# Output projection of the GLA mixer: a fifth contraction pair moved to the sum-of-blocks product, with the transposed activations laid out anew

A Trainium2 kernel in Tile, reviewed for correctness before it was run.

## The reference

~~~python
import math
import jax, jax.numpy as jnp
from jax import lax
import numpy as np
D_MODEL = 2048
BATCH = 1
SEQ = 256
DEPTH = 1
CHUNK = 64
N_MIXERS = 2
EPS = 1e-6
GLA_HEADS = 4
GLA_KEY_WIDTH = D_MODEL // 2
GLA_VAL_WIDTH = D_MODEL
GLA_DK = GLA_KEY_WIDTH // GLA_HEADS
GLA_DV = GLA_VAL_WIDTH // GLA_HEADS
GLA_GATE_RANK = 16
GLA_GATE_TEMP = 16.0
GLA_IN_WIDTH = 2 * GLA_KEY_WIDTH + 2 * GLA_VAL_WIDTH + GLA_GATE_RANK
S5_WIDTH = D_MODEL // 2
S5_GROUP = 16
S5_GROUPS = S5_WIDTH // S5_GROUP
S5_STATE = 64
S5_DT_MIN = 1e-3
S5_DT_MAX = 1e-1
S5_EIG_CLIP = -1e-4
MLP_HIDDEN = 4 * D_MODEL
kernel_name = "hybrid_gla_s5_stream_block"
def _rmsnorm(x, g):
    xf = x.astype(jnp.float32)
    y = xf * lax.rsqrt(jnp.mean(xf * xf, axis=-1, keepdims=True) + EPS)
    return (y * g.astype(jnp.float32)).astype(x.dtype)
def _gla_mixer(h, w_in, w_gate_up, b_gate, o_norm, w_out):
    bsz, seq, _ = h.shape
    nc = seq // CHUNK
    proj = h @ w_in
    q, k, v, r, g_low = jnp.split(
        proj,
        [GLA_KEY_WIDTH, 2 * GLA_KEY_WIDTH, 2 * GLA_KEY_WIDTH + GLA_VAL_WIDTH,
         2 * GLA_KEY_WIDTH + 2 * GLA_VAL_WIDTH], axis=-1)
    log_a = jax.nn.log_sigmoid((g_low @ w_gate_up + b_gate).astype(jnp.float32)) / GLA_GATE_TEMP
    def to_chunks(t, dh):
        return t.reshape(bsz, nc, CHUNK, GLA_HEADS, dh).transpose(1, 0, 3, 2, 4).astype(jnp.float32)
    qc = to_chunks(q, GLA_DK) * (GLA_DK ** -0.5)
    kc = to_chunks(k, GLA_DK)
    vc = to_chunks(v, GLA_DV)
    ac = to_chunks(log_a, GLA_DK)
    cum = jnp.cumsum(ac, axis=3)
    total = cum[:, :, :, -1:, :]
    k_dec = kc * jnp.exp(total - cum)
    chunk_decay = jnp.exp(total[:, :, :, 0, :])
    def step(state, xs):
        q_c, k_c, v_c, d_c = xs
        state = d_c[..., None] * state + jnp.einsum('bhck,bhcv->bhkv', k_c, v_c)
        return state, jnp.einsum('bhck,bhkv->bhcv', q_c, state)
    s0 = jnp.zeros((bsz, GLA_HEADS, GLA_DK, GLA_DV), jnp.float32)
    _, o = lax.scan(step, s0, (qc, k_dec, vc, chunk_decay))
    o = o * lax.rsqrt(jnp.mean(o * o, axis=-1, keepdims=True) + EPS) * o_norm.astype(jnp.float32)
    o = o.transpose(1, 0, 3, 2, 4).reshape(bsz, seq, GLA_VAL_WIDTH).astype(h.dtype)
    return (o * jax.nn.silu(r)) @ w_out
def _s5_mixer(h, w_in, lam_re, lam_im, log_dt, b_re, b_im, c_re, c_im, d_skip, w_out):
    bsz, seq, _ = h.shape
    u = (h @ w_in).astype(jnp.float32)
    ug = u.reshape(bsz, seq, S5_GROUPS, S5_GROUP)
    lr = jnp.minimum(lam_re.astype(jnp.float32), S5_EIG_CLIP)
    li = lam_im.astype(jnp.float32)
    dt = jnp.exp(log_dt.astype(jnp.float32))[:, None]
    mag = jnp.exp(lr * dt)
    ang = li * dt
    ab_re = mag * jnp.cos(ang)
    ab_im = mag * jnp.sin(ang)
    den = lr * lr + li * li
    nr = ab_re - 1.0
    f_re = (nr * lr + ab_im * li) / den
    f_im = (ab_im * lr - nr * li) / den
    br = b_re.astype(jnp.float32)
    bi = b_im.astype(jnp.float32)
    bb_re = f_re[..., None] * br - f_im[..., None] * bi
    bb_im = f_re[..., None] * bi + f_im[..., None] * br
    bu_re = jnp.einsum('gnc,blgc->blgn', bb_re, ug)
    bu_im = jnp.einsum('gnc,blgc->blgn', bb_im, ug)
    a_re = jnp.broadcast_to(ab_re, bu_re.shape)
    a_im = jnp.broadcast_to(ab_im, bu_im.shape)
    def combine(e1, e2):
        a1r, a1i, b1r, b1i = e1
        a2r, a2i, b2r, b2i = e2
        return (a2r * a1r - a2i * a1i,
                a2r * a1i + a2i * a1r,
                a2r * b1r - a2i * b1i + b2r,
                a2r * b1i + a2i * b1r + b2i)
    _, _, x_re, x_im = lax.associative_scan(combine, (a_re, a_im, bu_re, bu_im), axis=1)
    y = (jnp.einsum('gcn,blgn->blgc', c_re.astype(jnp.float32), x_re)
         - jnp.einsum('gcn,blgn->blgc', c_im.astype(jnp.float32), x_im))
    y = y.reshape(bsz, seq, S5_WIDTH) + d_skip.astype(jnp.float32) * u
    y = jax.nn.gelu(y).astype(h.dtype)
    val, gate = jnp.split(y @ w_out, 2, axis=-1)
    return val * jax.nn.sigmoid(gate)
def _sq_relu_mlp(h, w_up, w_down):
    a = jax.nn.relu(h @ w_up)
    return (a * a) @ w_down
def setup_inputs(seed: int = 0) -> dict:
    key = jax.random.key(seed)
    ks = jax.random.split(key, 24)
    n_gla = len(range(0, DEPTH, N_MIXERS))
    n_s5 = len(range(1, DEPTH, N_MIXERS))
    res_scale = (2 * DEPTH) ** -0.5
    def nrm(k, shape, scale):
        return jax.random.normal(k, shape, jnp.float32) * scale
    def gain(k, shape):
        return 1.0 + 0.02 * jax.random.normal(k, shape, jnp.float32)
    lam_im0 = math.pi * jnp.arange(S5_STATE, dtype=jnp.float32)
    return {
        'x': jax.random.normal(ks[0], (BATCH, SEQ, D_MODEL), jnp.float32),
        'gla_norm': gain(ks[1], (n_gla, D_MODEL)),
        'gla_w_in': nrm(ks[2], (n_gla, D_MODEL, GLA_IN_WIDTH), D_MODEL ** -0.5),
        'gla_w_gate_up': nrm(ks[3], (n_gla, GLA_GATE_RANK, GLA_KEY_WIDTH), GLA_GATE_RANK ** -0.5),
        'gla_b_gate': 1.0 + 0.1 * jax.random.normal(ks[4], (n_gla, GLA_KEY_WIDTH), jnp.float32),
        'gla_o_norm': gain(ks[5], (n_gla, GLA_DV)),
        'gla_w_out': nrm(ks[6], (n_gla, GLA_VAL_WIDTH, D_MODEL), GLA_VAL_WIDTH ** -0.5 * res_scale),
        's5_norm': gain(ks[7], (n_s5, D_MODEL)),
        's5_w_in': nrm(ks[8], (n_s5, D_MODEL, S5_WIDTH), D_MODEL ** -0.5),
        's5_lam_re': -0.5 + 0.01 * jax.random.normal(ks[9], (n_s5, S5_GROUPS, S5_STATE), jnp.float32),
        's5_lam_im': lam_im0 + 0.01 * jax.random.normal(ks[10], (n_s5, S5_GROUPS, S5_STATE), jnp.float32),
        's5_log_dt': jax.random.uniform(ks[11], (n_s5, S5_GROUPS), jnp.float32,
                                        minval=math.log(S5_DT_MIN), maxval=math.log(S5_DT_MAX)),
        's5_b_re': nrm(ks[12], (n_s5, S5_GROUPS, S5_STATE, S5_GROUP), (2 * S5_GROUP) ** -0.5),
        's5_b_im': nrm(ks[13], (n_s5, S5_GROUPS, S5_STATE, S5_GROUP), (2 * S5_GROUP) ** -0.5),
        's5_c_re': nrm(ks[14], (n_s5, S5_GROUPS, S5_GROUP, S5_STATE), (2 * S5_STATE) ** -0.5),
        's5_c_im': nrm(ks[15], (n_s5, S5_GROUPS, S5_GROUP, S5_STATE), (2 * S5_STATE) ** -0.5),
        's5_d': jax.random.normal(ks[16], (n_s5, S5_WIDTH), jnp.float32),
        's5_w_out': nrm(ks[17], (n_s5, S5_WIDTH, 2 * D_MODEL), S5_WIDTH ** -0.5 * res_scale),
        'mlp_norm': gain(ks[18], (DEPTH, D_MODEL)),
        'mlp_w_up': nrm(ks[19], (DEPTH, D_MODEL, MLP_HIDDEN), D_MODEL ** -0.5),
        'mlp_w_down': nrm(ks[20], (DEPTH, MLP_HIDDEN, D_MODEL), MLP_HIDDEN ** -0.5 * res_scale),
        'final_norm': gain(ks[21], (D_MODEL,)),
    }
def reference(x, gla_norm, gla_w_in, gla_w_gate_up, gla_b_gate, gla_o_norm, gla_w_out,
              s5_norm, s5_w_in, s5_lam_re, s5_lam_im, s5_log_dt, s5_b_re, s5_b_im,
              s5_c_re, s5_c_im, s5_d, s5_w_out, mlp_norm, mlp_w_up, mlp_w_down, final_norm):
    h = x
    for i in range(DEPTH):
        j = i // N_MIXERS
        if i % N_MIXERS == 0:
            h = h + _gla_mixer(_rmsnorm(h, gla_norm[j]), gla_w_in[j], gla_w_gate_up[j],
                               gla_b_gate[j], gla_o_norm[j], gla_w_out[j])
        else:
            h = h + _s5_mixer(_rmsnorm(h, s5_norm[j]), s5_w_in[j], s5_lam_re[j], s5_lam_im[j],
                              s5_log_dt[j], s5_b_re[j], s5_b_im[j], s5_c_re[j], s5_c_im[j],
                              s5_d[j], s5_w_out[j])
        h = h + _sq_relu_mlp(_rmsnorm(h, mlp_norm[i]), mlp_w_up[i], mlp_w_down[i])
    return _rmsnorm(h, final_norm)
_drawn_inputs = setup_inputs
def setup_inputs(seed=0):
    import zlib
    import numpy as np
    out = dict(_drawn_inputs(seed))
    spreads = {}
    factors = {'gla_norm': 3.213,
     'gla_b_gate': 2.736,
     'gla_o_norm': 6.637,
     'mlp_norm': 12.239,
     'final_norm': 7.629}
    for name, (base, spread) in spreads.items():
        noise = np.random.default_rng([zlib.crc32(name.encode()), seed]).standard_normal(out[name].shape)
        drawn = base * np.exp(spread * noise) if base else spread * noise
        out[name] = __import__('jax').numpy.asarray(drawn.astype(out[name].dtype))
    for name, factor in factors.items():
        out[name] = (out[name] * factor).astype(out[name].dtype)
    return out
~~~

## The kernel before

This version passed the check below.

Parts that the change does not touch are left out, as marked.

~~~python
from collections import deque
from contextlib import ExitStack, contextmanager
import concourse.bass as bass
import concourse.tile as tile
from concourse import mybir
from concourse._compat import with_exitstack
from concourse.masks import make_identity
F32 = mybir.dt.float32
F32R = mybir.dt.float32r
AF = mybir.ActivationFunctionType
ALU = mybir.AluOpType
P = 128
T = 256
NT = T // P
D = 2048
KT = D // P
HEADS = 4
DK = 256
DV = 512
KEYW = HEADS * DK
RANK = 16
CHUNK = 64
GATE_TEMP = 16.0
HID = 8192
EPS = 1e-6
G = 1024
GT = 512
WMAX = G + RANK
SLOT = 1088
WRAP = 16
ROW = 320
CUT = 12
OFF = 48
EVEN = (5, 6)
MR = 2 * GT
ROUNDS = HID // MR
WARM = 8
FINE = 3
@with_exitstack
def tile_gla_mlp(ctx, tc, x, xt, cols, w_vg, w_in, w_gate, w_out, w_up, w_down, final_norm, out):
    nc = tc.nc
    const = ctx.enter_context(tc.tile_pool(name="const", bufs=1))
    big = ctx.enter_context(tc.tile_pool(name="big", bufs=2))
    mid = ctx.enter_context(tc.tile_pool(name="mid", bufs=1))
    wpool = ctx.enter_context(tc.tile_pool(name="wpool", bufs=5))
    tmp = ctx.enter_context(tc.tile_pool(name="tmp", bufs=2))
    st = ctx.enter_context(tc.tile_pool(name="st", bufs=3))
    psum = ctx.enter_context(tc.tile_pool(name="psum", bufs=1, space=bass.MemoryType.PSUM))
    dram = ctx.enter_context(tc.tile_pool(name="dram", bufs=1, space=bass.MemoryType.DRAM))
    acc_free, aux_free = deque(range(6)), deque([6, 7])
    def psum_bank(i, name="acc"):
        return psum.tile([P, 512], F32, tag=f"b{i}", name=name)
# ... lines 53 to 78 left out
    def slots():
        return [wpool.tile([P, SLOT], F32R, tag=i, name=i) for i in ("hi", "lo")]
# ... lines 81 to 90 left out
    def raw_tile():
        if n_raw[0] is not None:
            n_raw[0] += 1
            if n_raw[0] % 7 == 0:
                return wpool.tile([P, G], F32, tag="more", name="raw", bufs=1)
        return wpool.tile([P, WMAX], F32, tag="raw", name="raw", bufs=6)
    def weights(src, n, pieces=None, room=None, gap=None):
# ... lines 98 to 100 left out
        for s in (slice(*p) for p in loads):
            dst = raw[:, s]
            if len(src.shape) == 3:
                dst = dst.rearrange("p (i c) -> p i c", i=2)
                with ExitStack() as order:
                    if n_raw[0] == 7:
                        order.enter_context(tc.issue_after(last_load[0].ins))
                    last_load[0] = nc.sync.dma_start(out=dst, in_=src)
                between = SLOT - OFF - 2 * GT if gap else 0
                to = [a[:, OFF - between : OFF + 2 * GT + between].rearrange("p (i c) -> p i c", i=2)[:, :, between:] for a in to]
                copy_hi(to[0], dst)
                with ExitStack() as order:
# ... lines 113 to 170 left out
    MADE_OUT = ((1, 1), (1, 6), (2, 1), (2, 6), (3, 1), (3, 6))
    MADE_DOWN = ()
    MADE_AT = (1, 5, 19, 24, 36, 40)
    made = {}
    def make_sums(key, src):
        made[key] = dram.tile([2, P, G], F32, tag=f"made{len(made)}", name="made")
# ... lines 177 to 198 left out
    HALF = [(0, 512), (512, 1024)]
# ... lines 200 to 206 left out
    colt = const.tile([P, 44], F32, name="colt")
# ... lines 208 to 212 left out
    ones = const.tile([P, P], F32, name="ones")
    nc.vector.memset(ones, 1.0)
    warm = aux_bank()
    for _ in range(WARM):
        nc.tensor.matmul(warm[:, :P], ones, ones, start=True, stop=True)
    one = const.tile([P, 1], F32, name="one")
    nc.scalar.copy(one, ones[:, :1])
    ident = const.tile([P, P], F32, name="ident")
    make_identity(nc, ident)
    mhalf = const.tile([P, 33], F32, name="mhalf")[:, :1]
    nc.gpsimd.memset(mhalf, -0.5)
    zz = big.tile([P, 2, 8, T], F32, tag="C", name="zz")
    kab = big.tile([P, 2, 8, T], F32, tag="C", name="kab")
    xs = [
        [
            big.tile([P, n * ROW + 64], F32R, tag=k + i, name="x" + k, bufs=1)[:, OFF : OFF + n * ROW].rearrange("p (k t) -> p k t", t=ROW)
            for i in "hl"
        ]
        for k, n in (("A", CUT), ("E", KT - CUT))
    ]
    def x_row(kt, lo, hi):
        return [a[:, kt - CUT * (kt >= CUT), lo:hi] for a in xs[kt >= CUT]]
    stream_x = lambda kt: x_row(kt, WRAP, WRAP + T)
    xe_gt = mid.tile([P, 4 * T], F32R, tag="ee", name="xe_gt")
    xe = xe_gt[:, : 2 * T].rearrange("p (i k s) -> p i k s", i=2, k=2)
    def plain_x(kt, t):
        return x_row(kt, t * P, (t + 1) * P)
    def row_x(kt, t):
        if kt in EVEN and t == 0:
            return [xe[:, i, EVEN.index(kt)] for i in range(2)]
        return plain_x(kt, t)
    def wrap_input(part, lo, hi):
        h, l = (a[:, lo:hi] for a in xs[part])
        nc.scalar.copy(h[:, :, T : T + WRAP], h[:, :, :WRAP].bitcast(F32))
        nc.vector.tensor_copy(l[:, :, T : T + WRAP], l[:, :, :WRAP].bitcast(F32))
    def from_bank(dst, bank):
        b = bank.rearrange("p (i t) -> p i t", i=2)
        nc.scalar.copy(dst[:, :, WRAP:T], b[:, :, : T - WRAP])
        nc.vector.tensor_copy(dst[:, :, :WRAP], b[:, :, T - WRAP :])
    xv = xt.rearrange("p (kt t) -> p kt t", t=T)
    xr = zz.rearrange("p a b t -> p (a b) t")
    cuts = [(0, 512), (512, 768), (768, WMAX)]
    x_done = [0]
    x_loads = {0: 1, 1: 2, 2: 4, 4: 7, 7: 10, 10: 13, 13: KT}
    def input_tile(kt):
        if kt in x_loads:
            s = slice(x_done[0], x_loads[kt])
            with ExitStack() as order:
                if kt >= 7:
                    order.enter_context(tc.issue_after(last_load[0].ins))
                nc.sync.dma_start(out=xr[:, s, :], in_=xv[:, s, :])
            x_done[0] = x_loads[kt]
        with ExitStack() as order:
            if kt >= FINE:
                order.enter_context(tc.issue_after(last_hi[0].ins))
                order.enter_context(tc.issue_after(last_lo[0].ins))
            split_input(kt)
        pieces = [(0, 256), (256, 512), (512, WMAX)]
        loads = {0: pieces, 1: [(0, 512), (512, WMAX)], 2: [(0, WMAX)]}
        return (loads[kt], pieces) if kt in loads else None
    def split_input(kt):
        if kt == KT - 1:
            wrap_input(0, 0, CUT)
        h, l = x_row(kt, 0, T)
        nc.scalar.activation(h, xr[:, kt, :], AF.Copy, scale=g1(kt))
        nc.vector.scalar_tensor_tensor(l, xr[:, kt, :], g1(kt), h.bitcast(F32), op0=ALU.mult, op1=ALU.subtract)
        if kt in EVEN:
            i = EVEN.index(kt)
            nc.scalar.copy(xe[:, 0, i], h[:, :P].bitcast(F32))
            nc.vector.tensor_copy(xe[:, 1, i], l[:, :P].bitcast(F32))
    h = const.tile([P, NT, D], F32, name="h")
    GR = 64 + RANK
    wgu = mid.tile([GR, KEYW], F32, tag="db", name="wgu")
    wgs = mid.tile([GR, KEYW + 64], F32R, tag="qt", name="wgs")[:, OFF : OFF + KEYW]
    r1 = const.tile([P, NT], F32, name="r1")
    r1k = const.tile([P, NT], F32, name="r1k")
    def clear_gate():
        nc.gpsimd.memset(wgu, 0.0)
        nc.gpsimd.memset(gn, 0.0)
    def load_h(t, half):
        c = slice(half * G, (half + 1) * G)
        with tc.issue_after(last_load[0].ins):
            nc.sync.dma_start(out=h[:, t, c], in_=x[t * P : (t + 1) * P, c])
    def load_gate():
        for p in (0, 32, 64):
            with tc.issue_after(last_load[0].ins):
                nc.sync.dma_start(out=wgu[p : p + RANK, :], in_=w_gate)
    ms1 = st.tile([P, NT], F32, name="ms1")
    def rsqrt(dst, ms):
        nc.gpsimd.tensor_tensor(dst, ms, mhalf, op=ALU.pow)
    def token_ssq(t):
        nc.scalar.activation(
            kab[:, 0].rearrange("p b c -> p (b c)"), h[:, t, :], AF.Square,
            accum_out=ms1[:, t : t + 1],
        )
    def token_rsqrt():
        nc.vector.tensor_scalar(ms1, ms1, 1.0 / D, EPS, op0=ALU.mult, op1=ALU.add)
        for t in range(NT):
            rsqrt(r1[:, t : t + 1], ms1[:, t : t + 1])
        nc.vector.tensor_scalar(r1k, r1, DK ** -0.5, None, op0=ALU.mult)
    def split_gate():
        nc.scalar.copy(wgs, wgu)
        nc.vector.tensor_tensor(wgs[64:GR, :], wgu[64:GR, :], wgs[64:GR, :].bitcast(F32), op=ALU.subtract)
    nothing = lambda: None
    side.extend([clear_gate] + [nothing] * 8 + [load_gate, lambda: load_h(0, 0), lambda: load_h(0, 1)])
    side.extend([lambda: (load_h(1, 0), load_h(1, 1), split_gate())])
    side.extend([lambda: token_ssq(0), lambda: (token_ssq(1), token_rsqrt())])
    vh = big.tile([P, NT, D], F32R, tag="B", name="vh")
    vl = big.tile([P, NT, D], F32R, tag="B", name="vl")
    gn = tmp.tile([P, NT, GR], F32, tag="t512", name="gn", bufs=1)
    def put_v(bank, n, t, c0):
        nc.scalar.activation(vh[:, t, c0 : c0 + n], bank[:, :n], AF.Copy, scale=r1[:, t : t + 1])
        nc.vector.scalar_tensor_tensor(
            vl[:, t, c0 : c0 + n], bank[:, :n], r1[:, t : t + 1],
            vh[:, t, c0 : c0 + n].bitcast(F32), op0=ALU.mult, op1=ALU.subtract,
        )
    acc = natural(plain_x, rows(w_vg, 0, WMAX), WMAX, cuts, ahead=input_tile)
    flush()
    wrap_input(1, 0, KT - CUT)
    for t in range(NT):
        put_v(acc[t][0], 512, t, 0)
        put_v(acc[t][1], 256, t, 512)
        put_v(acc[t][2], 256, t, 768)
        for p in (0, 32, 64):
            nc.scalar.activation(gn[:, t, p : p + RANK], acc[t][2][:, T : T + RANK], AF.Copy, scale=r1[:, t : t + 1])
    gt = xe_gt[:GR, 2 * T : 3 * T]
    db = None
    dq = const.tile([P, 8, 2], F32, name="dq")
    z0, z1 = (zz[:, i].rearrange("p a t -> p (a t)") for i in range(2))
    z1v = zz[:, 1].rearrange("p a (b s) -> p a b s", b=2)
    z0v = zz[:, 0].rearrange("p a (b s) -> p a b s", b=2)
    z0c = zz[:, 0].rearrange("p a (b s) -> p a b s", b=4)
    def turn_gate():
        b = acc_banks(1)[0]
        for t in range(NT):
            nc.tensor.transpose(b[:GR, t * P : (t + 1) * P], gn[:, t, :], ident)
        nc.scalar.copy(gt, b[:GR, :T])
        m = slice(32, 32 + RANK)
        nc.vector.tensor_tensor(gt[m, :], b[m, :T], gt[m, :].bitcast(F32), op=ALU.subtract)
    def gate_logits(i):
        b = acc_banks(1)[0]
        for j in range(2):
            c = 2 * i + j
            nc.tensor.matmul(b[:, j * T : (j + 1) * T], wgs[:, c * P : (c + 1) * P], gt, start=True, stop=True)
        for j in range(2):
            c = 2 * i + j
            o = slice(c * T, (c + 1) * T)
            s = b[:, j * T : (j + 1) * T]
            nc.scalar.activation(z0[:, o], s, AF.Abs, bias=bg(c))
            nc.vector.tensor_scalar(z1[:, o], s, bg(c), 0.0, op0=ALU.add, op1=ALU.min)
    def part(i):
        return slice(i * KEYW, (i + 1) * KEYW), slice(4 * i, 4 * i + 4)
    def gate_exp():
        nc.scalar.activation(z0, z0, AF.Exp, scale=-1.0)
    def gate_ln():
        nc.scalar.activation(z0, z0, AF.Ln, bias=1.0)
    def gate_log(i):
        o, _ = part(i)
        nc.vector.tensor_tensor(z1[:, o], z1[:, o], z0[:, o], op=ALU.subtract)
    def gate_scan(c):
        for lo, hi, before in ((0, P, 0.0), (T - CHUNK, T, 0.0), (P, T - CHUNK, zz[:, 0, c, T - 1 :])):
            nc.vector.tensor_tensor_scan(
                zz[:, 0, c, lo:hi], ones[:, : hi - lo], zz[:, 1, c, lo:hi], before, op0=ALU.mult, op1=ALU.add
            )
    def gate_spans(i):
        _, c = part(i)
        end = z0c[:, c, 1:3, CHUNK - 1 :].to_broadcast([P, 4, 2, P])
        nc.vector.tensor_tensor(z1v[:, c], end, z0v[:, c], op=ALU.subtract)
    def gate_spans_even():
        nonlocal db
        db = mid.tile([P, 8, 2, CHUNK], F32, tag="db", name="db")
        end = z0c[:, :, 0::3, CHUNK - 1 :].to_broadcast([P, 8, 2, CHUNK])
        nc.vector.tensor_tensor(db, end, z0c[:, :, 0::3, :], op=ALU.subtract)
    def gate_decays():
        nc.scalar.activation(z1, z1, AF.Exp, scale=1.0 / GATE_TEMP)
# ... lines 388 to 410 left out
    QW = T + 3 * CHUNK
    qt = mid.tile([P, 8, QW], F32, tag="qt", name="qt")
    def extend_q(c):
        nc.scalar.copy(qt[:, c, T : T + CHUNK], qt[:, c, CHUNK:P])
        nc.vector.tensor_tensor(
            qt[:, c, T + CHUNK :].rearrange("p (b s) -> p b s", b=2),
            qt[:, c, P:T].rearrange("p (b s) -> p b s", b=2),
            dq[:, c, :].unsqueeze(2).to_broadcast([P, 2, CHUNK]),
            op=ALU.mult,
        )
    for half in range(2):
        acc = turned(stream_x, w_in, half * GT, even=())
        for b in range(2):
            c0 = 4 * half + 2 * b
            from_bank(qt[:, c0 : c0 + 2], acc[b])
        side.extend([lambda c=c: extend_q(c) for c in range(4 * half, 4 * half + 4)])
    at = big.tile([P, 2, HEADS, 3 * P + 64], F32R, tag="C", name="at")
    ath, atl = ([at[:, i, hd, OFF : OFF + 3 * P] for hd in range(HEADS)] for i in range(2))
    def scores(hd, banks=None):
        ba, bb = banks or (aux_bank(), aux_bank())
        c0 = 2 * hd
        def mm(o, k, q):
            for c in range(2):
                nc.tensor.matmul(o, kab[:, k[0], c0 + c, k[1] : k[1] + P], q(qt[:, c0 + c]), start=c == 0, stop=c == 1)
        mm(bb[:, P:T], (1, 0), lambda q: q[:, :T].rearrange("p (b s) -> p b s", b=4)[:, 0::3])
        mm(ba[:, CHUNK:T], (0, 0), lambda q: q[:, T:])
        mm(bb[:, :P], (0, P), lambda q: q[:, P:T])
        a_h, a_l = ath[hd], atl[hd]
        first, last = slice(0, CHUNK), slice(CHUNK, P)
        for t, parts, b, src, dst, n in (
            (0, slice(0, P), ba, CHUNK, CHUNK, 3 * CHUNK),
            (0, first, bb, P, 0, CHUNK),
            (1, slice(0, P), bb, 0, T, CHUNK),
            (1, last, bb, T - CHUNK, T + CHUNK, CHUNK),
        ):
            o = slice(dst, dst + n)
            nc.scalar.activation(a_h[parts, o], b[parts, src : src + n], AF.Copy, scale=r1[parts, t : t + 1])
            nc.vector.scalar_tensor_tensor(
                a_l[parts, o], b[parts, src : src + n], r1[parts, t : t + 1], a_h[parts, o].bitcast(F32),
                op0=ALU.mult, op1=ALU.subtract,
            )
        for a in (a_h, a_l):
            nc.gpsimd.memset(a[last, :CHUNK].bitcast(F32), 0.0)
            nc.gpsimd.memset(a[first, T + CHUNK :].bitcast(F32), 0.0)
    def two_scores(hd):
        spare = [psum_bank(i, "aux") for i in list(acc_free)[:2]]
        scores(hd)
        scores(hd + 1, spare)
    side.extend([nothing] * 4 + [lambda: two_scores(0), nothing, lambda: two_scores(2)])
    make_all()
    acc = natural(row_x, rows(w_in, 3 * KEYW), G, HALF, order=even_at(9, 11))
    flush()
    for t in range(NT):
        for c in range(2):
            put_v(acc[t][c], 512, t, G + 512 * c)
    on = big.tile([P, NT, D], F32, tag="C", name="on")
    def attend(hd, t):
        o = aux_bank()
        blocks = [(0, 0)] if t == 0 else [(0, P), (1, T)]
        vs = slice(hd * DV, (hd + 1) * DV)
        n = 0
        for src, lo in blocks:
            a_h, a_l = (a[hd][:, lo : lo + P] for a in (ath, atl))
            for s, v in ((a_h, vh), (a_h, vl), (a_l, vh)):
                halves(o, s, v[:, src, vs], n == 0, n == 3 * len(blocks) - 1)
                n += 1
        ss = st.tile([P, 1], F32, tag="oss", name="oss")
        sq = tmp.tile([P, DV], F32, tag="t512", name="sq", bufs=1)
        nc.scalar.activation(sq, o, AF.Square, scale=r1k[:, t : t + 1], accum_out=ss)
        nc.vector.tensor_scalar(ss, ss, 1.0 / DV, EPS, op0=ALU.mult, op1=ALU.add)
        rs = st.tile([P, 1], F32, tag="ors", name="ors")
        rsqrt(rs, ss)
        nc.vector.tensor_scalar(on[:, t, vs], o, r1k[:, t : t + 1], rs, op0=ALU.mult, op1=ALU.mult)
    side.extend([lambda: None] + [lambda hd=hd, t=t: attend(hd, t) for hd in range(HEADS) for t in range(NT)])
    oth = otl = None
    some = mid.tile([P, 7, 512], F32, tag="qt", name="some")
    def gate_out(acc, c0):
        for c in range(2):
            for t in range(NT):
                lo = c0 + 512 * c
                s = some[:, 2 * c + t]
                nc.scalar.activation(s, acc[t][c], AF.Silu, scale=r1[:, t : t + 1])
                nc.vector.tensor_tensor(on[:, t, lo : lo + 512], on[:, t, lo : lo + 512], s, op=ALU.mult)
    S3, S2, S1, S4, A12, A11, A22, A21 = range(8)
    def form_sums(f, tt):
        tt(f[:, S3], f[:, A21], f[:, A11], ALU.subtract)
        tt(f[:, S2 : S1 + 1], f[:, A22 : A22 + 1].to_broadcast([P, 2, P]), f[:, 0::7], ALU.add)
        tt(f[:, S4], f[:, A12], f[:, S2], ALU.subtract)
    FORMED = (0, 1, 6, 7)
    in_forms = lambda a: a.rearrange("p (f s) -> p f s", f=8)
    raw_forms = [in_forms(some[:, 4:6].rearrange("p a b -> p (a b)")), in_forms(mid.tile([P, G], F32, tag="db", name="form"))]
    def turn_pair(kp, bank, gain, to):
        raw_form = raw_forms[kp % 2]
        for i in range(2):
            s = bank[:, i * T : (i + 1) * T].rearrange("p (t s) -> p t s", t=NT)
            nc.scalar.activation(raw_form[:, A12 + 1 - i :: 2], s, AF.Copy, scale=gain(2 * kp + i))
        form_sums(raw_form, lambda o, x, y, op: nc.vector.tensor_tensor(o, x, y, op=op))
        nc.scalar.copy(to[0], raw_form)
        nc.vector.tensor_tensor(to[1], raw_form, to[0].bitcast(F32), op=ALU.subtract)
    def turn(src, row, gain, q, forms_of=None, banks=None):
        bs = banks or [aux_bank(), aux_bank()]
        for i in range(4):
            kt, b, o = 4 * q + i, bs[i // 2], i % 2 * T
            for t in range(NT):
                newest[0] = nc.tensor.matmul(
                    b[:, o + t * P : o + (t + 1) * P], src[:, t, kt * P : (kt + 1) * P], ident, is_transpose=True,
                    start=i % 2 == t == 0, stop=i % 2 == t == 1, skip_group_check=True,
                ).ins
        for kp in (2 * q, 2 * q + 1):
            if forms_of and kp in FORMED:
                turn_pair(kp, bs[kp - 2 * q], gain, forms_of(kp))
                continue
            for kt in (2 * kp, 2 * kp + 1):
                i = kt - 4 * q
                b, o = bs[i // 2], i % 2 * T
                s = b[:, o : o + T].rearrange("p (t s) -> p t s", t=NT)
                dh, dl = row(kt)
                nc.scalar.activation(dh, s, AF.Copy, scale=gain(kt))
                nc.vector.scalar_tensor_tensor(dl, s, gain(kt), dh.bitcast(F32), op0=ALU.mult, op1=ALU.subtract)
    once_x = lambda kt, t: (plain_x if kt == EVEN[1] else row_x)(kt, t)
    acc = natural(once_x, rows(w_in, 4 * KEYW), G, HALF, order=even_at(0, 6))
    flush()
    gate_out(acc, 0)
    oth, otl = (big.tile([P, KT * T + 192], F32R, tag="B", name="ot" + i) for i in "hl")
    of_pairs = big.tile([P, 4 * G + 64], F32R, tag="C", name="of")[:, OFF:-16].rearrange("p (b i f s) -> p b i f s", b=2, i=2, f=8)
    BOTH = (4, 5)
    def forms_o(kp):
        if kp < 2:
            return [of_pairs[:, kp, i] for i in range(2)]
        c = (12 * T + OFF + 128, OFF)[kp - 6]
        return [in_forms(a[:, c : c + G]) for a in (oth, otl)]
    def place_o(kt):
        e = BOTH[0]
        if kt in BOTH:
            return e * T + 64 + (kt - e) * (T + 64), P + OFF
        return kt * T + (OFF if kt < e else OFF + 128), P
    def row_o(kt, t):
        if kt // 2 in FORMED:
            return [a[:, (A11, A21)[t] - kt % 2] for a in forms_o(kt // 2)]
        o, d = place_o(kt)
        return [a[:, o + t * d : o + t * d + P] for a in (oth, otl)]
    def turned_o(kt):
        o, d = place_o(kt)
        return [a[:, o : o + 2 * d].rearrange("p (t s) -> p t s", t=NT)[:, :, :P] for a in (oth, otl)]
    gain_o = lambda kt: go(kt % 4)
    def turns(src, row, gain, q0):
        return [f for q in (q0, q0 + 1) for f in (nothing, lambda q=q: turn(src, row, gain, q))]
    two = lambda a: a.rearrange("p (f s) -> p f s", f=2)
    out_banks = {}
    def begin_out(g):
        for t in range(NT):
            out_banks[g, t] = bank = psum_bank(out_ids[2 * (g % 2) + t])
            nc.scalar.copy(bank, h[:, t, g * GT : (g + 1) * GT])
    def spare_out(g):
        return [psum_bank(out_ids[2 * (1 - g % 2) + t], "aux") for t in range(NT)]
    side.extend([nothing] * 2 + [lambda: (
        turn(on, turned_o, gain_o, 0, forms_o),
        turn(on, turned_o, gain_o, 1, forms_o, [psum_bank(i, "aux") for i in r_banks[4:]]),
    )])
    side.extend([nothing] * 7 + [lambda: begin_out(0)])
    r_banks = list(acc_free)
    out_ids = r_banks[4:] + r_banks[:4]
    acc = natural(once_x, rows(w_in, 5 * KEYW), G, HALF, order=even_at(3, 5))
    flush()
    gate_out(acc, G)
    hs = const.tile([P, NT, 4], F32, name="hs")
    GROUPS = D // GT
    comb = some[:, 0:3].rearrange("p a b -> p (a b)").rearrange("p (f s) -> p f s", f=6)
    @contextmanager
    def then_mm():
        with ExitStack() as order:
            if last_mm[0]:
                order.enter_context(tc.issue_after(last_mm[0]))
            yield
        last_mm[0] = newest[0]
    made_o = []
    def out_group(g, order, summed, between):
        tt = nc.vector.tensor_tensor
        banks = [out_banks[g, t] for t in range(NT)]
        sums_banks = []
        begun = set()
        pending = None
        block = lambda i, n=1: slice(i * T, (i + n) * T)
        def product(bank, o, a, w, n, last=False):
            for x in a[: 2 - n]:
                for d in range(0, w.shape[-1], T):
                    newest[0] = nc.tensor.matmul(
                        bank[:, o + d : o + d + T], x, w[:, d : d + T],
                        start=bank in sums_banks and bank.name not in begun, stop=last, skip_group_check=True,
                    ).ins
                    begun.add(bank.name)
        def products(these, w, last=False):
            with then_mm():
                for n in range(2):
                    for bank, o, a, c in these:
                        product(bank, o, a, w[n][:, c], n, last and n == 1)
        for step, kp in enumerate(order):
            by = kp in summed
            ready = made.get((None, g, kp))
            raw = raw_tile()[:, : 2 * GT]
            src = w_out[2 * kp * P : 2 * (kp + 1) * P, g * GT : (g + 1) * GT].rearrange("(i p) c -> p i c", p=P)
            if ready is not None:
                if not made_o:
                    made_o.extend(big.tile([P, 4 * G + 64], F32R, tag="C", name="pre")[:, : 4 * G].rearrange("p (b i c) -> b p i c", b=2, i=2))
                ready_in = made_o[0]
                made_o.reverse()
                last_load[0] = nc.sync.dma_start(out=raw[:, T:GT], in_=src[:, 0, T:])
                last_load[0] = nc.sync.dma_start(out=raw[:, GT:], in_=src[:, 1])
                for i in range(2):
                    last_load[0] = nc.sync.dma_start(out=ready_in[:, i].bitcast(F32), in_=ready[i])
                ready = [ready_in[:, i] for i in range(2)]
            elif by:
                for i in range(2):
                    last_load[0] = nc.sync.dma_start(out=raw[:, i * GT : (i + 1) * GT], in_=src[:, i])
                nc.gpsimd.dma_start(out=raw[:, :T], in_=src[:, 0, T:], accum_op=ALU.add)
            else:
                last_load[0] = nc.sync.dma_start(out=raw.rearrange("p (i c) -> p i c", i=2), in_=src)
            w = parts(raw, 2 * GT, slots(), [(T * by, 2 * GT)])
            if by:
                if not sums_banks:
                    sums_banks.extend(psum_bank(i) for i in out_ids[4:])
                f = forms_o(kp)
                at = lambda k, f=f: [a[:, k] for a in f]
                p16, p57 = sums_banks
                products([(p16, 0, at(A11), block(1)), (banks[0], T, at(A12), block(3)), (banks[0], 0, at(S4), block(2))], w)
                u = raw.rearrange("p (f s) -> p f s", f=4)
                if not ready:
                    with tc.issue_after(last_lo[0].ins):
                        weight_sums(u)
            else:
                for t, i in ((0, 0), (0, 1), (1, 0), (1, 1)):
                    products([(banks[t], 0, row_o(2 * kp + i, t), block(2 * i, 2))], w, step == len(order) - 1 and i == 1)
            if pending:
                pending()
                pending = None
            if step in between:
                with tc.issue_after(last_hi[0].ins), tc.issue_after(last_lo[0].ins), then_mm():
                    between[step]()
            if by:
                def pending(u=raw, at=at, final=kp == [k for k in order if k in summed][-1], to=ready):
                    if not to:
                        to = slots()
                        for a in range(2):
                            copy_hi(*(x.rearrange("p (f s) -> p f s", f=4)[:, a::2] for x in (to[0][:, :G], u)))
                        with tc.issue_after(last_lo[0].ins):
                            last_lo[0] = tt(to[1][:, :G], u, to[0][:, :G].bitcast(F32), op=ALU.subtract)
                    products([
                        (p57, 0, at(S1), block(0)), (p16, T, at(S2), block(2)),
                        (p57, T, at(S3), block(1)), (banks[1], T, at(A22), block(3)),
                    ], to, final)
                    if final:
                        nc.scalar.copy(comb[:, 1:3], two(p16))
                        nc.scalar.copy(comb[:, 0:4:3], two(p57))
                        tt(comb[:, 2], comb[:, 1], comb[:, 2], op=ALU.add)
                        tt(comb[:, 0], comb[:, 0], comb[:, 2], op=ALU.subtract)
                        tt(comb[:, 4], comb[:, 0], comb[:, 3], op=ALU.subtract)
                        tt(comb[:, 5], comb[:, 2], comb[:, 3], op=ALU.add)
        for t in range(NT):
            o = h[:, t, g * GT : (g + 1) * GT].rearrange("p (f s) -> p f s", f=2)
            tt(o, two(banks[t]), comb[:, 4 * t : 4 * t + 2], op=ALU.add)
    def ssq_h(g):
        for t in range(NT):
            sq = tmp.tile([P, GT], F32, tag="t512", name="sq", bufs=1)
            nc.scalar.activation(sq, h[:, t, g * GT : (g + 1) * GT], AF.Square, accum_out=hs[:, t, g : g + 1])
    ORDER = (3, 0, 2, 1, 4, 7, 6, 5), (1, 3, 7, 2, 0, 6, 4, 5)
    newest[0] = None
    ordered[0] = True
    out_group(0, ORDER[0], FORMED, {
        1: lambda: (turn(on, turned_o, gain_o, 2), turn(on, turned_o, gain_o, 3, forms_o, spare_out(0))),
        3: lambda: begin_out(1),
    })
    hth, htl = (big.tile([P, KT, T], F32R, tag="A" + i, name="h" + i, bufs=1) for i in "hl")
    turned_h = lambda kt: [a[:, kt, :].rearrange("p (t s) -> p t s", t=NT) for a in (hth, htl)]
    for g in range(1, GROUPS):
        out_group(g, ORDER[1], FORMED, {
            2: lambda: turn(h, turned_h, g2, g - 1), 4: lambda: ssq_h(g - 1),
            **({3: lambda: begin_out(g + 1)} if g + 1 < GROUPS else {}),
        })
    sums = [big.tile([P, 4, T], F32, tag="E" + i, name="sums", bufs=1) for i in "hl"]
    sums += [mid.tile([P, 4, T], F32, tag=i, name="sums") for i in ("db", "ee")]
    r2 = const.tile([P, NT], F32, name="r2")
    def scale2():
        ssq_h(GROUPS - 1)
        ms2 = st.tile([P, NT], F32, name="ms2")
        nc.vector.reduce_sum(ms2, hs, axis=mybir.AxisListType.X)
        nc.vector.tensor_scalar(ms2, ms2, 1.0 / D, EPS, op0=ALU.mult, op1=ALU.add)
        for t in range(NT):
            rsqrt(r2[:, t : t + 1], ms2[:, t : t + 1])
    def scale2_diagonals():
        for t in range(NT):
            nc.vector.tensor_scalar(free_work[:, t * P : (t + 1) * P], ident, r2[:, t : t + 1], None, op0=ALU.mult)
    def last_turn():
        b = psum_bank(others[-1], "row")
        with then_mm():
            for t in range(NT):
                c = slice(t * P, (t + 1) * P)
                newest[0] = nc.tensor.matmul(b[:, c], ones, free_work[:, c], start=True, stop=True).ins
        with then_mm():
            turn(h, turned_h, g2, 3)
        nc.scalar.copy(r2row, b[:, :T])
    side.extend([nothing] * 3 + [scale2, nothing, scale2_diagonals] + [nothing] * 2 + [last_turn])
    KP = MR // P // 2
    work = mid.tile([P, 2 * G + T], F32, tag="qt", name="work")
    form, free_work, r2row = (work[:, slice(*c)] for c in ((0, G), (G, 2 * G), (2 * G, 2 * G + T)))
    acts = [[None] * (KP // 2) for _ in range(ROUNDS)]
    def order_of(m):
        return range(GROUPS)[:: 1 if m % 2 else -1]
    def by_sums(m, g, kp):
        if m == ROUNDS - 1:
            return (g, kp) in ((0, 2), (0, 3), (1, 2))
        return m < ROUNDS - 2 or g != order_of(m)[-1] or kp == 1
    LEAD = KT + 2
    UPS = ROUNDS * MR // GT * KT // 2
    firsts, others = list(acc_free)[:2], list(acc_free)[2:]
    free = deque([*firsts, *aux_free, *others])
    def matmul(o, x, w, first, last):
        newest[0] = nc.tensor.matmul(o, x, w, start=first, stop=last, skip_group_check=True).ins
    def up():
        ended = deque()
        n_steps = [0]
        def piece():
            if ended:
                with tc.issue_after(last_lo[0].ins), tc.issue_after(last_hi[0].ins):
                    ended.popleft()()
                if n_steps[0] == UPS:
                    last_end[0], last_sum[0] = (i or j for i, j in zip(newest_form, (last_end[0], last_sum[0])))
        for m in range(ROUNDS):
            for q in range(MR // GT):
                taken = [free.popleft() for _ in range(2)]
                acc = [psum_bank(i, "up") for i in taken]
                even = ((4,), (0,))[q] if m == 0 else (6,) if (m, q) in ((ROUNDS // 2 - 1, 0), (ROUNDS - 1, 1)) else ()
                for kp in range(KT // 2):
                    yield from up_step(acc, m * MR + q * GT, kp, even)
                    n_steps[0] += 1
                    piece()
                    yield
                if m == 0:
                    flush()
                ended.extend(ends(m, q, acc, taken))
        while ended:
            yield
            piece()
            yield
    def up_step(acc, c0, kp, even):
        w = pair_of(w_up, kp, c0, even)
        def products(i, n):
            for j in range(GT // P):
                k = 1 - j % 2
                o = acc[j // 2][:, k * T : (k + 1) * T]
                for a in ((hth, htl), (hth,))[n]:
                    matmul(
                        o, w[n][:, i, j * P : (j + 1) * P], a[:, 2 * kp + i],
                        kp == i == n == 0 and a is hth and j % 2 == 0, kp == KT // 2 - 1 and n == 1,
                    )
        for i in range(2):
# ... lines 766 to 778 left out
    def ends(m, q, acc, taken):
        act = big.tile([P, 4 * G + 64], F32R, tag="BC"[q], name="act")[:, OFF:-16]
# ... lines 781 to 989 left out
    fb = mid.tile([P, D], F32, tag="qt", name="fb")
    nc.scalar.dma_start(out=fb, in_=final_norm.unsqueeze(0).to_broadcast([P, D]))
    hf = big.tile([P, NT, D], F32, tag="Ah", name="hf", bufs=1)
    fs = const.tile([P, NT, 6], F32, name="fs")
    n_fs = [0] * NT
    def square(t, src):
        n = src.shape[-1]
        sq = tmp.tile([P, 512], F32, tag="t512", name="sqf", bufs=1)
# ... lines 998 to 1006 left out
    KL = MR // P
    LAST, ROOM = 6, 2
    room = big.tile([P, 2, ROOM, G], F32R, tag="Al", name="room", bufs=1)
# ... lines 1010 to 1038 left out
    for t in range(NT):
        for c, (lo, hi) in enumerate(cuts[t]):
# ... lines 1041 to 1047 left out
            some = st.tile([P, 1], F32, tag="some", name="some")
# ... lines 1049 to 1051 left out
            sf = st.tile([P, 1], F32, tag="sf", name="sf")
# ... lines 1053 to 1055 left out
        rf = st.tile([P, 1], F32, tag="rf", name="rf")
# ... lines 1057 to 1064 left out
def kernel(**inputs):
# ... lines 1066 to 1090 left out
    for name, a in given.items():
        a = _np.ascontiguousarray(a)
        arrays[f"in_{name}"] = a
        args.append(nc.dram_tensor(f"in_{name}", a.shape, _mybir.dt.from_np(a.dtype), kind="ExternalInput").ap())
    args.append(nc.dram_tensor("out_0", (T, D), _mybir.dt.float32, kind="ExternalOutput").ap())
# ... lines 1096 to 1100 left out
~~~

## The change

The output projection computes some contraction pairs with seven block products instead of eight, from stored sums of activation blocks. The change adds pair 5 to that set for column groups 1 to 3, while group 0 keeps its four pairs. Pair 5's eight-block form takes the space in `oth`/`otl` that row tiles 8 to 11 used. Row tiles 8 and 9 move to a new tile, `apart`, in the `ee` slot, and `ms1` drops to one buffer to return some SBUF.

~~~diff
--- before.py
+++ after.py
@@ -296,9 +296,9 @@
     def load_gate():
         for p in (0, 32, 64):
             with tc.issue_after(last_load[0].ins):
                 nc.sync.dma_start(out=wgu[p : p + RANK, :], in_=w_gate)
-    ms1 = st.tile([P, NT], F32, name="ms1")
+    ms1 = st.tile([P, NT], F32, name="ms1", bufs=1)
     def rsqrt(dst, ms):
         nc.gpsimd.tensor_tensor(dst, ms, mhalf, op=ALU.pow)
     def token_ssq(t):
         nc.scalar.activation(
@@ -495,9 +495,9 @@
     def form_sums(f, tt):
         tt(f[:, S3], f[:, A21], f[:, A11], ALU.subtract)
         tt(f[:, S2 : S1 + 1], f[:, A22 : A22 + 1].to_broadcast([P, 2, P]), f[:, 0::7], ALU.add)
         tt(f[:, S4], f[:, A12], f[:, S2], ALU.subtract)
-    FORMED = (0, 1, 6, 7)
+    FORMED = (0, 1, 5, 6, 7)
     in_forms = lambda a: a.rearrange("p (f s) -> p f s", f=8)
     raw_forms = [in_forms(some[:, 4:6].rearrange("p a b -> p (a b)")), in_forms(mid.tile([P, G], F32, tag="db", name="form"))]
     def turn_pair(kp, bank, gain, to):
         raw_form = raw_forms[kp % 2]
@@ -536,21 +536,28 @@
     BOTH = (4, 5)
     def forms_o(kp):
         if kp < 2:
             return [of_pairs[:, kp, i] for i in range(2)]
-        c = (12 * T + OFF + 128, OFF)[kp - 6]
+        c = (8 * T + OFF + 128, 12 * T + OFF + 128, OFF)[kp - 5]
         return [in_forms(a[:, c : c + G]) for a in (oth, otl)]
+    apart = mid.tile([P, 4 * T + 64], F32R, tag="ee", name="apart")
+    apart = [apart[:, c : c + 2 * T] for c in (OFF, 2 * T + OFF)]
+    APART = 4
     def place_o(kt):
         e = BOTH[0]
         if kt in BOTH:
             return e * T + 64 + (kt - e) * (T + 64), P + OFF
         return kt * T + (OFF if kt < e else OFF + 128), P
     def row_o(kt, t):
         if kt // 2 in FORMED:
             return [a[:, (A11, A21)[t] - kt % 2] for a in forms_o(kt // 2)]
+        if kt // 2 == APART:
+            return [a[:, kt % 2 * T + t * P : kt % 2 * T + (t + 1) * P] for a in apart]
         o, d = place_o(kt)
         return [a[:, o + t * d : o + t * d + P] for a in (oth, otl)]
     def turned_o(kt):
+        if kt // 2 == APART:
+            return [a[:, kt % 2 * T : (kt % 2 + 1) * T].rearrange("p (t s) -> p t s", t=NT) for a in apart]
         o, d = place_o(kt)
         return [a[:, o : o + 2 * d].rearrange("p (t s) -> p t s", t=NT)[:, :, :P] for a in (oth, otl)]
     gain_o = lambda kt: go(kt % 4)
     def turns(src, row, gain, q0):
@@ -671,12 +678,12 @@
     def ssq_h(g):
         for t in range(NT):
             sq = tmp.tile([P, GT], F32, tag="t512", name="sq", bufs=1)
             nc.scalar.activation(sq, h[:, t, g * GT : (g + 1) * GT], AF.Square, accum_out=hs[:, t, g : g + 1])
-    ORDER = (3, 0, 2, 1, 4, 7, 6, 5), (1, 3, 7, 2, 0, 6, 4, 5)
+    ORDER = (3, 0, 2, 1, 4, 7, 6, 5), (1, 3, 7, 2, 0, 6, 5, 4)
     newest[0] = None
     ordered[0] = True
-    out_group(0, ORDER[0], FORMED, {
+    out_group(0, ORDER[0], (0, 1, 6, 7), {
         1: lambda: (turn(on, turned_o, gain_o, 2), turn(on, turned_o, gain_o, 3, forms_o, spare_out(0))),
         3: lambda: begin_out(1),
     })
     hth, htl = (big.tile([P, KT, T], F32R, tag="A" + i, name="h" + i, bufs=1) for i in "hl")
~~~

## The check

The check is the build for the chip, then a run in the instruction-level simulator with its race detector on. The run must end, and the outputs must be finite and agree with the reference within bounds. The ways it can end:

A. it passes
B. a data race: two accesses to the same memory (SBUF, PSUM or DRAM) that nothing orders, a PSUM bank conflict among them
C. a semaphore race: a wait that different increments can meet, or an increment or clear that is not ordered with a wait and can change what the wait sees
D. deadlock or hang: instructions wait on each other for ever, whether the build finds the cycle, the simulator stops, or the run times out
E. NaN or inf turns up in an output or on the way
F. wrong values: finite, but they differ from the reference by more than the check allows
G. a read of memory that was never written or still holds another tile's data, or an access out of bounds
H. the build refuses the kernel: no space, an operand or instruction that the hardware rules do not allow, or a check of the builder such as low-precision accumulation
I. the chip stops the program with an error

## The review, before the run

**Layout of `oth`/`otl`** (4288 words each).
- Pair 7's form is at 48..1072.
- Row tiles 4 and 5 take 1088..1712, and 6 and 7 take 1712..2224.
- Pair 5's form starts at `8 * T + OFF + 128` = 2224 and ends at 3248.
- Pair 6's form is at 3248..4272.
- Nothing overlaps and all of it fits.

**`apart`.** The two halves are 48..560 and 560..1072 of 1088 words. `row_o` and `turned_o` use the same offsets, `kt % 2 * T + t * P`. Safe.

**Slot `ee`.** `apart` replaces `xe_gt`. The last read of `xe` is row tile 5 through `once_x` in the final `natural` call. The first write of `apart` is the turn with q=2, inside `out_group(0, ...)`, which is later. The last `row_o` read is in group 3, before `sums` takes the slot. No cycle is visible.

**Space.** `ee` grows by 256 bytes per partition. `ms1` returns about 64 if slots are padded to 32 bytes. The budget looks tight and some allocations are hidden, so a refusal is possible.

**PSUM and product order.** In groups 1 to 3, pair 5 is now the last summed pair, at step 6. Its `pending` runs after step 7's products, which carry the stop flag. Group 0 already did this with pair 6 at step 6 and pair 5 at step 7. `final` follows `order` and `summed`, so `comb` is still built once per group. Safe.

**Weights.** `made` has no entry for pair 5, so it takes the ordinary accumulate-DMA and `weight_sums` path that other pairs use. Safe.

**Who writes pair 5's form?** This place deserves the least trust. Pair 5 is row tiles 10 and 11, turned with q=2. The only call is `turn(on, turned_o, gain_o, 2)`, and it passes no `forms_of`. Inside `turn` the test is `if forms_of and kp in FORMED`. With `forms_of` None it is false, so `turn_pair` never runs for pair 5. The neighbouring q=3 call does pass `forms_o`.

The fallback branch writes `turned_o(10)` and `turned_o(11)`. These go by `place_o` to 2736..2992 and 2992..3248, which are blocks 4 to 7 of the new form. Blocks 0 to 3 (S3, S2, S1, S4) span 2224..2736. Row tiles 8 and 9 used to fill that span and now go to `apart`. No instruction writes 2224..2736 in either `oth` or `otl`.

**Consequences in order of execution.**
- Group 0 has `summed` = (0, 1, 6, 7), so pair 5 is read through `row_o`. Since 5 is in `FORMED`, `row_o(10, 0)` returns block A11 = 5, but the fallback put (10, t=0) in block 4 and (10, t=1) in block 5. `row_o(11, 0)` returns block 4, which holds (10, t=0). The operands are permuted: finite but wrong, with no stop here.
- Group 1 has `summed=FORMED`, so at step 6 `by` is true. `products([... (banks[0], T, at(A12), block(3)), (banks[0], 0, at(S4), block(2))], w)` reads S4, block 3, at 2608..2736. The tile never wrote these words. The `B` slot last held `vh` or `vl` there, whose 4096 words cover this range. The simulator refuses such a read. `pending` would next read S1, S2 and S3 from the same hole.

The unwritten read should stop the run before the output comparison sees group 0's wrong values. No other code shown fills the hole: in that code `form_sums` is reached only through `turn_pair`, and pairs 6 and 7 write elsewhere.

Chances: A 2%, B 2%, C 1%, D 2%, E 3%, F 6%, G 78%, H 5%, I 1%.

Forecast: G

## The result

The version read memory that it had not written, or went out of bounds.

~~~text
RuntimeError: Attempt to read data for sbuf tensor oth_3039 (id: 310) accessed memory that's potentially conflicting with
  - vl_114 (line 321, id: 25)
~~~

## The repair

A later version passed the same check. Against the failing version:

~~~diff
--- before.py
+++ after.py
@@ -677,19 +677,19 @@
             tt(o, two(banks[t]), comb[:, 4 * t : 4 * t + 2], op=ALU.add)
     def ssq_h(g):
         for t in range(NT):
             sq = tmp.tile([P, GT], F32, tag="t512", name="sq", bufs=1)
             nc.scalar.activation(sq, h[:, t, g * GT : (g + 1) * GT], AF.Square, accum_out=hs[:, t, g : g + 1])
     ORDER = (3, 0, 2, 1, 4, 7, 6, 5), (1, 3, 7, 2, 0, 6, 5, 4)
     newest[0] = None
     ordered[0] = True
     out_group(0, ORDER[0], (0, 1, 6, 7), {
-        1: lambda: (turn(on, turned_o, gain_o, 2), turn(on, turned_o, gain_o, 3, forms_o, spare_out(0))),
+        1: lambda: (turn(on, turned_o, gain_o, 2, forms_o), turn(on, turned_o, gain_o, 3, forms_o, spare_out(0))),
         3: lambda: begin_out(1),
     })
     hth, htl = (big.tile([P, KT, T], F32R, tag="A" + i, name="h" + i, bufs=1) for i in "hl")
     turned_h = lambda kt: [a[:, kt, :].rearrange("p (t s) -> p t s", t=NT) for a in (hth, htl)]
     for g in range(1, GROUPS):
         out_group(g, ORDER[1], FORMED, {
             2: lambda: turn(h, turned_h, g2, g - 1), 4: lambda: ssq_h(g - 1),
             **({3: lambda: begin_out(g + 1)} if g + 1 < GROUPS else {}),
         })
~~~

## Why

**The fault.** The change enlarges the set, `FORMED = (0, 1, 5, 6, 7)`, and points every reader of pair 5 at the eight-block layout. The producer was not told. Pair 5 is row tiles 10 and 11, and both are transposed by the q=2 call:

`turn(on, turned_o, gain_o, 2)`

That call passes no `forms_of`. Inside `turn`, the choice is made by `if forms_of and kp in FORMED:`. With `forms_of` None the test is false, so `turn_pair` never runs for pair 5 and the tiles are written plainly through `turned_o`.

**The arithmetic.** `forms_o(5)` starts at `8 * T + OFF + 128` = 2224, and each block is 128 words.

- S3, S2, S1 and S4 are blocks 0 to 3, words 2224 to 2736.
- A12, A11, A22 and A21 are blocks 4 to 7, words 2736 to 3248.
- `place_o(10)` gives 2736 and `place_o(11)` gives 2992, so the plain writes fill blocks 4 to 7 only.

Before the change, row tiles 8 and 9 filled words 2224 to 2736. They now go to `apart`, so nothing in `oth` or `otl` writes that span.

**Order of events.** Group 0 has `(0, 1, 6, 7)` as `summed`, so it reads pair 5 through `row_o`. This returns blocks 5, 7, 4 and 6 for (10,0), (10,1), (11,0) and (11,1). Those blocks hold (10,1), (11,1), (10,0) and (11,0). The operands are permuted, but every word was written, so nothing stops.

Group 1 uses `FORMED` as `summed`. In `ORDER[1]` pair 5 comes at step 6, after six other pairs. Its first `products` call reads A11 (block 5, written), then A12 (block 4, written), then S4 (block 3, words 2608 to 2736, unwritten). In `product`, `a[: 2 - n]` takes the `oth` half first when n is 0.

The tile took its slot from tag `B`, where `vh` and `vl` lived. The words that `oth` has not written still belong to the earlier tile. The message agrees: a read of `oth_3039` conflicts with `vl_114`.

**The repair.** Its one changed line passes `forms_o` to the q=2 call. For pair 5, `turn_pair` now writes all eight blocks in both halves, the rounded form in `oth` and the remainder in `otl`, so blocks 0 to 3 hold the sums. It also places row tile 10 in blocks 5 and 7 and row tile 11 in blocks 4 and 6, as `row_o` expects. So it cures the unwritten read and group 0's permuted operands alike; it does not merely silence the check. Pair 4 is not in `FORMED`, so it still takes the plain branch into `apart`.

The repaired version keeps `apart`, `ms1` with one buffer, the new `ORDER` and the new offsets, and it passes. None of those lines had to change, though the move to `apart` is what left words 2224 to 2736 unwritten.

**Not settled.** The message names neither the reading instruction nor an address. That the first read of unwritten words is S4 of pair 5 in group 1 follows from the code. The size of the error from group 0's permutation alone was not run.

## On a chip

By the code, yes: nothing fills blocks 0 to 3 of pair 5's form, so TensorE would multiply whatever the slot still held, presumably values of `vl` and `vh`, and groups 1 to 3 of `h` would be wrong. Group 0 would be wrong too, from the permuted operands. This rests on the code alone; no chip run is shown.

## The review in hindsight

The review was right in cause and letter. The step that decided it was asking who writes pair 5's form and following the q=2 call to `if forms_of and kp in FORMED`, where the missing argument makes the test false.

It then computed the two spans, 2736 to 3248 written and 2224 to 2736 unwritten, and saw that moving row tiles 8 and 9 to `apart` had emptied the second.

It also separated the two consequences by time. Group 0 reads permuted but written blocks and goes on, while group 1 reads S4 and stops. That separation is what put G ahead of F.

It left open whether `vh` or `vl` lay under the tile; the message answers that for `oth`, naming `vl_114`. No real flaw is visible in the argument.

## What to carry to other kernels

When an item is added to a set that selects a data layout, check every place that writes the item as well as every place that reads it. Here the readers tested the set alone, while the writer also needed an optional argument that one call did not pass. When other data is moved away to make room, list which instruction now writes each word of the vacated span before the first read of it.
